# A change to a kernel

A Trainium2 kernel in raw Bass. Each change is traced through the code before it is run; then its result is given, and at the end why.

## The inputs

From the reference program:

~~~python
D_MODEL = 1024
BATCH = 1
SEQ = 1024
DEPTH = 2
PLE_DIM = 256
MIX_WIDTH = D_MODEL
N_EVEN = (DEPTH + 1) // 2
N_ODD = DEPTH // 2
DEEPNORM_ALPHA = (2.0 * DEPTH) ** 0.25
DEEPNORM_BETA = (8.0 * DEPTH) ** -0.25
LN_EPS = 1e-5
RMS_EPS = 1e-6
DN_HEADS = 4
DN_DK = 128
DN_DV = 128
DN_WIDTH = DN_HEADS * DN_DV
DN_QKV = 2 * DN_HEADS * DN_DK + DN_WIDTH
DN_AB = 4 * DN_HEADS
DN_CONV = 5
DN_CHUNK = 64
RK_HEADS = 8
RK_HEAD = 64
RK_WIDTH = RK_HEADS * RK_HEAD
RK_DECAY_LORA = 64
RK_ICLR_LORA = 64
RK_SHIFT = 3 * RK_WIDTH + 2 * RK_DECAY_LORA + RK_ICLR_LORA
RK_GN_EPS = 64e-5
EVEN_SPLITS = [DN_QKV, DN_QKV + DN_AB, DN_QKV + DN_AB + DN_WIDTH, DN_QKV + DN_AB + DN_WIDTH + RK_SHIFT]
EVEN_IN = DN_QKV + DN_AB + DN_WIDTH + RK_SHIFT + RK_WIDTH
RK_SPLITS = [RK_WIDTH, 2 * RK_WIDTH, 3 * RK_WIDTH, 3 * RK_WIDTH + RK_DECAY_LORA, 3 * RK_WIDTH + 2 * RK_DECAY_LORA]
HY_WIDTH = MIX_WIDTH
HY_ORDER = 2
HY_SHORT = 3
HY_EMB = 33
HY_FILTER_WIDTH = 64
HY_TARGET = 1e-2
def setup_inputs(seed=0):
    out = dict(first_inputs(seed))
    for name, value in second_inputs(seed + 1).items():
        if name != "x":
            out[name + "_2"] = value
    return out
def setup_inputs(seed=0):
    import zlib
    import numpy as np
    out = dict(_drawn_inputs(seed))
    spreads = {}
    factors = {'dn_norm': 8.0,
     'rk_w2': 8.0,
     'rk_a0': 8.0,
     'rk_a2': 2.967,
     'rk_k_k': 8.0,
     'rk_k_a': 8.0,
     'rk_r_k': 4.063,
     'rk_ln_w': 8.0,
     'rk_ln_b': 8.0,
     'hy_conv_b': 8.0,
     'hy_ffn_w1': 5.451,
     'hy_ffn_b1': 8.0,
     'hy_ffn_w2': 5.875,
     'hy_ffn_b2': 8.0,
     'hy_ffn_w3': 5.767,
     'hy_ffn_b3': 8.0,
     'hy_ffn_freq': 8.0,
     'hy_ffn_out': 5.511,
     'hy_deltas': 8.0,
     'ple_norm': 4.399,
     'ada_b_2': 3.422,
     'norm1_gain_2': 8.0,
     'mla_q_a_gain_2': 8.0,
     'mla_w_q_b_2': 3.943,
     'mla_kv_a_gain_2': 8.0,
     'mla_q_gain_2': 8.0,
     'mla_k_gain_2': 8.0,
     'nsa_q_gain_2': 8.0,
     'nsa_kc_gain_2': 8.0,
     'nsa_ks_gain_2': 8.0,
     'nsa_kw_gain_2': 8.0,
     'cmp_pos_k_2': 8.0,
     'cmp_w1_k_2': 5.369,
     'cmp_w2_k_2': 5.106,
     'cmp_pos_v_2': 8.0,
     'norm2_gain_2': 8.0}
    for name, (base, spread) in spreads.items():
        noise = np.random.default_rng([zlib.crc32(name.encode()), seed]).standard_normal(out[name].shape)
        drawn = base * np.exp(spread * noise) if base else spread * noise
        out[name] = jnp.asarray(drawn.astype(out[name].dtype))
    for name, factor in factors.items():
        out[name] = (out[name] * factor).astype(out[name].dtype)
    return out
~~~

## The kernel

This version passes the check below. Parts that the changes do not touch are left out, as marked.

~~~python
from contextlib import ExitStack
import numpy as np
import concourse.bass as bass
from concourse import mybir
F32 = mybir.dt.float32
I32 = mybir.dt.int32
F32R = mybir.dt.float32r
BF16 = mybir.dt.bfloat16
ALU = mybir.AluOpType
ACT = mybir.ActivationFunctionType
AX = mybir.AxisListType
ds = bass.ds
T = 1024
D = 1024
P = 128
# ... lines 16 to 27 left out
class Stage:
    def __init__(self, nc, tag):
        self.nc, self.tag, self.sems, self.ctx = nc, tag, [], ExitStack()
    def sb(self, name, shape, dt=F32):
        return self.ctx.enter_context(self.nc.sbuf_tensor(f"{self.tag}_{name}", shape, dt))
    def sb2(self, name, shape):
        with self.nc.sbuf_tensor(f"{self.tag}_{name}_plain", shape, F32) as plain:
# ... lines 35 to 38 left out
    def sem(self, name):
        self.sems.append(self.nc.alloc_semaphore(name=f"{self.tag}_{name}"))
# ... lines 41 to 50 left out
class Kept:
    def __init__(self, nc, name, tiles, split=False):
# ... lines 53 to 55 left out
        if split:
            self.hi = make("_hi")
            with nc.sbuf_tensor(f"kept_{name}_lo_plain", [P, tiles, T], F32) as plain:
# ... lines 59 to 64 left out
    def tile_at(self, n):
        return self.t[:, n, :]
    def free(self):
        self.ctx.close()
class Following:
    def __init__(self, nc, tag, wt):
        self.ctx = ExitStack()
        self.ring = self.ctx.enter_context(nc.sbuf_tensor(f"{tag}_ring", [P, 2, 8, P], F32))
        self.w_in = [nc.alloc_semaphore(name=f"{tag}_first_w{u}") for u in range(2)]
        self.stored = nc.alloc_semaphore(name=f"{tag}_given_stored")
# ... lines 75 to 77 left out
class SecondNorm:
    def __init__(self, nc, gains, first_w):
        self.ctx = ExitStack()
        sb = lambda name, *shape: self.ctx.enter_context(nc.sbuf_tensor(f"second_{name}", list(shape), F32))
        self.h, self.ident, self.gain = sb("h", P, 8, T), sb("ident", P, P), sb("gain", P, 2, 8)
        self.inv, self.raw = sb("inv", P, 8), sb("raw", P, 8, P)
        self.gain_in, self.w_in, self.stored = (nc.alloc_semaphore(name=f"second_{n}") for n in ("gain_in", "w_in", "stored"))
# ... lines 85 to 151 left out
class Modulation(Beside):
    KT = 8
    def __init__(self, st, a, dst, lo, hi, per_turn, room=None):
        self.NB = per_turn
        self.a, self.dst, self.lo, self.count = a, dst, lo, hi - lo
# ... lines 157 to 160 left out
        self.mod = st.sb("mod", [P, 64])
# ... lines 162 to 173 left out
    def sync_last(self, sp):
        sp.wait_ge(self.vec, 3)
        for lo, n in ((self.lo, self.count), (48 + 8 * self.part, 8)):
            sp.dma_start(self.dst[:, lo:lo + n], self.mod[:, lo:lo + n]).then_inc(self.stored, 16)
# ... lines 178 to 213 left out
class RopeTables(Beside):
    start = 0
    def __init__(self, st, a, c, dst, room=None):
        self.a, self.consts, self.dst = a, c, dst
# ... lines 218 to 245 left out
    def scalar_turn(self, act, i):
# ... lines 247 to 252 left out
        act.dma_start(self.dst[ds(i, 1)].rearrange("a p t -> (a p) t"), self.z[:, :]).then_inc(self.stored, 16)
# ... lines 254 to 288 left out
def linear(nc, tag, srcs, kt, wt, nt, dst, kind="copy", side=(), side_row=(0, 0), col=None, width=T,
# ... lines 290 to 293 left out
    with Stage(nc, tag) as st:
# ... lines 295 to 318 left out
        def out(i, u):
            if kept_out:
                return dst.tile(i if pair else 2 * i + u)
# ... lines 322 to 332 left out
        with nc.Block(no_gpsimd_drain=True) as block:
# ... lines 334 to 440 left out
            def _(act):
# ... lines 442 to 450 left out
                def turn_(i):
                    for u in range(2):
# ... lines 453 to 462 left out
                        if not kept_out and (not pair or u == 1):
# ... lines 464 to 466 left out
                            act.dma_start(rows(dst, r), os[:, v, :]).then_inc(stored[v], 16)
# ... lines 468 to 471 left out
def norm(nc, tag, src, kt, dst, scale, bias, eps, average, centre=False, gains=None):
    with Stage(nc, tag) as st:
# ... lines 474 to 485 left out
        pm = st.ps("mean", [P, 2, H2])
# ... lines 487 to 494 left out
        with nc.Block(no_gpsimd_drain=True) as block:
            @block.sync
            def _(sp):
# ... lines 498 to 502 left out
                if not kept_out:
                    for k in range(kt):
                        sp.wait_ge(out_ready, k + 1)
                        sp.dma_start(rows(dst, k * P), y[:, k, :]).then_inc(stored, 16)
# ... lines 507 to 542 left out
            def _(dve):
                if centre:
                    dve.wait_ge(mean_done, 1)
                    for k in range(kt):
                        dve.tensor_tensor(y[:, k, :], x[:, k, :], flat(pm), ALU.subtract).then_inc(centred, 1)
# ... lines 548 to 558 left out
                if parts_out:
                    for k in range(kt):
                        dve.wait_ge(out_ready, k + 1)
                        upper(dve, dst.hi[:, k, :], y[:, k, :]).then_inc(upper_done, 1)
                        dve.wait_ge(upper_done, k + 1)
                        lower(dve, dst.lo[:, k, :], y[:, k, :], dst.hi[:, k, :]).then_inc(lower_done, 1)
def linear_conv(nc, tag, x, wt, nt, taps, w, dst, bias=False, silu=False, l2=None, shift=False,
# ... lines 566 to 569 left out
    with Stage(nc, tag) as st:
# ... lines 571 to 601 left out
        with nc.Block(no_gpsimd_drain=True) as block:
# ... lines 603 to 739 left out
            def _(pool):
                with pool.Fori(0, turns) as i:
                    extra.gpsimd_turn(pool, i)
                    for u in range(2):
                        pool.wait_ge(ready[u], per * i + per)
                        pool.dma_start(rows(dst, (2 * i + u) * P), last[:, u, :]).then_inc(stored[u], 16)
# ... lines 746 to 751 left out
def delta_net(nc, tag, qkv, ab, a_log, dt_bias, consts, dst):
    NCH = T // P
# ... lines 754 to 756 left out
    with Stage(nc, tag) as st:
# ... lines 758 to 762 left out
        lc = st.sb("lc", [P, 2, NCH, 4])
# ... lines 764 to 767 left out
        const_in, gate, gate_act, gate_t, zeroed = (
            st.sem(n) for n in ("const_in", "gate", "gate_act", "gate_t", "zeroed"))
# ... lines 770 to 793 left out
        with nc.Block(no_gpsimd_drain=True) as block_:
# ... lines 795 to 1005 left out
            def _(act):
# ... lines 1007 to 1009 left out
                act.wait_ge(gate, 3)
                act.activation(ge[:, :], ga[:, :], ACT.Exp, scale=-1.0).then_inc(gate_act, 1)
                act.wait_ge(gate, 4)
# ... lines 1013 to 1047 left out
                def store(d, k):
# ... lines 1049 to 1054 left out
                    act.dma_start(tiled(dst[d])[:, :, chunk(d, k) * P:chunk(d, k) * P + P], b["o"][:, :, :]).then_inc(s["stored"], 16)
# ... lines 1056 to 1093 left out
            def _(pe):
                pe.wait_ge(gate, 6)
# ... lines 1096 to 1100 left out
                pe.wait_ge(gate, 7)
# ... lines 1102 to 1105 left out
                pe.wait_ge(gate, 8)
# ... lines 1107 to 1289 left out
RH = 64
RPAIRS = 4
RCH = T // RH
def front(nc, tag, x, fill, wt, a, c, qkv, s_rk, gates, decayed, shared, last_decay):
# ... lines 1294 to 1318 left out
    with Stage(nc, tag) as st:
# ... lines 1320 to 1365 left out
        with nc.Block(no_gpsimd_drain=True) as block:
# ... lines 1367 to 1531 left out
            def _(act):
# ... lines 1533 to 1562 left out
                def exponentials(u, d):
                    before, upto, after = ((exc[0], cum[0], tot[0]) if d == 0 else (tot[1], cum[1], exc[1]))
# ... lines 1565 to 1754 left out
def rwkv(nc, tag, decayed, shared, last_decay, consts, early, yk, early_in, prefetch):
# ... lines 1756 to 1759 left out
    with Stage(nc, tag) as st:
# ... lines 1761 to 1790 left out
        with nc.Block(no_gpsimd_drain=True) as block:
            @block.sync
            def _(sp):
# ... lines 1794 to 1809 left out
                for d in range(2):
                    sp.wait_ge(per[d]["y_out"], RCH - GROUP)
# ... lines 1812 to 1825 left out
            def _(pe):
# ... lines 1827 to 1864 left out
                def read_state(d, k):
# ... lines 1866 to 1869 left out
                    pe.wait_ge(s["g_ready"], min(k + 2, RCH))
# ... lines 1871 to 2024 left out
def mixer_outputs(nc, tag, mix, early, yk, early_in, early_count, gates, shared, c, dn_cols, rk_cols):
# ... lines 2026 to 2029 left out
    before = [sum(rk[:j]) for j in range(NT + 1)]
    place = [{0: (14, 15, 16, 17), 1: (12, 13, 18, 19), 2: (0, 1, 2, 3), 3: (4, 5, 6, 7)}[t] if r else (3 * t, 3 * t + 1, 3 * t + 2)
             for r, t in zip(rk, tile)]
    with Stage(nc, tag) as st:
# ... lines 2034 to 2051 left out
        def gate(j):
# ... lines 2053 to 2060 left out
        with nc.Block(no_gpsimd_drain=True) as block:
# ... lines 2062 to 2129 left out
            def _(act):
                def silu(j):
                    if rk[j]:
                        act.wait_ge(loaded[tile[j]], 16 * (2 if tile[j] == 1 else 4))
                    act.activation(gate(j), gate(j), ACT.Silu).then_inc(silu_done, 1)
# ... lines 2135 to 2154 left out
                def top(j):
                    act.wait_ge(out, j + 1)
                    act.activation(mix.hi[:, k_of(j), :].bitcast(F32R), result(j), ACT.Copy).then_inc(upper_m, 1)
# ... lines 2158 to 2175 left out
            def _(dve):
# ... lines 2177 to 2188 left out
                def norm_rk(j):
# ... lines 2190 to 2205 left out
                    dve.tensor_tensor(v, v, gate(j), ALU.mult).then_inc(out, 1)
                def norm_dn(j):
# ... lines 2208 to 2214 left out
                    dve.tensor_tensor(y, y, gate(j), ALU.mult).then_inc(out, 1)
                def low(j):
                    dve.wait_ge(upper_m, j + 1)
                    lower(dve, mix.lo[:, k_of(j), :], result(j), mix.hi[:, k_of(j), :]).then_inc(lower_m, 1)
# ... lines 2219 to 2226 left out
                for j in range(NT):
# ... lines 2228 to 2233 left out
                    if j:
                        low(j - 1)
                    if j + 2 < NT:
                        invert(j + 2)
                low(NT - 1)
def reduce_angle(dve, ch, z, n, shift=0.0):
    ch(dve.tensor_scalar(n, z, 1 / TWO_PI, shift, ALU.mult, ALU.add))
    ch(dve.tensor_scalar(n, n, MAGIC, None, ALU.add))
    ch(dve.tensor_scalar(n, n, MAGIC, None, ALU.subtract))
    for part in (PI_1, PI_2, PI_3):
# ... lines 2244 to 2250 stand in the diff
        room = lambda n, count: held.t[:, n:n + count, :]
        raw_w, w_hi, w_lo = after.ring, st.sb("w_hi", [P, 2, 8, P]), st.sb("w_lo", [P, 2, 8, P])
        raw, acc, hid, z = room(8, 8), room(0, 2), held.tile_at(5), held.tile_at(6)
        pre = st.sb("pre", [P, 2, T + 2])
        wc = st.sb("taps", [P, NT, TAPS + 1])
        feats, w1, w23 = held.t[0:33, 2, :], st.sb("w1", [33, 2, HW]), st.sb("w23", [HW, 2, 2, HW])
        cw, wo = st.sb("cols", [P, 4]), room(3, 2).rearrange("p n (f c) -> p (n f) c", c=H2)
        delta, times = room(16, 4).rearrange("p n (f c) -> p n f c", f=2), st.sb("times", [P, 2, 8])
        s_out, d_out = (held.tile_at(n).rearrange("p (f c) -> p f c", f=2) for n in (7, 20))
# ... lines 2260 to 2281 left out
        modulation = Modulation(st, a, mod, 0, 16, 8, room=(raw.rearrange("p n (k m) -> p n k m", m=P),
                                                          room(5, 2).rearrange("p n (k m) -> p (n k) m", m=P)))
        tables = RopeTables(st, a, c, rope, room=[held.tile_at(n) for n in (16, 17, 18)])
        with nc.Block(no_gpsimd_drain=True) as block:
            @block.sync
            def _(sp):
                sp.wait_ge(after.w_in[0], 16)
# ... lines 2289 to 2296 left out
                for j in range(NU):
                    q, k, u = j // PER_Q, j % PER_Q, j % 2
                    sp.wait_ge(plus, j + 1)
                    sp.dma_start(pm[q, 0, k * P:(k + 1) * P, :], s_out[:, u, :]).then_inc(s_stored[u], 16)
                    sp.wait_ge(minus, j + 1)
                    sp.dma_start(pm[q, 1, k * P:(k + 1) * P, :], d_out[:, u, :]).then_inc(d_stored[u], 16)
                    if k == 3 and q:
                        sp.wait_ge(nvec, 2 * q)
                        sp.dma_start(inv_norm[q - 1], nrm[:, :]).then_inc(nstored, 16)
# ... lines 2306 to 2311 stand in the diff
                    sp.wait_ge(s_stored[u], 16 * NU // 2)
                    sp.wait_ge(d_stored[u], 16 * NU // 2)
                sp.wait_ge(nstored, 64)
                sp.wait_ge(after.stored, 128)
                modulation.sync_last(sp)
                tables.sync_last(sp)
            @block.gpsimd
            def _(pool):
                def load(n):
                    pool.wait_ge(w_lower[n % 2], n // 2)
                    pool.dma_start(raw_w[:, n % 2, :, :], after.wt(n)).then_inc(w_in[n % 2], 16)
                def sums(j):
                    u = j % 2
                    own = total[j // PER_Q % 2]
                    if j % PER_Q == 0:
                        pool.wait_ge(lower_x, 8)
                        pool.wait_ge(after.stored, 128)
# ... lines 2329 to 2341 left out
                for n in range(NW):
                    for j in units_at(n):
                        sums(j)
                    if n < NT:
                        pool.wait_ge(tap, TAPS * n + TAPS)
                        pool.dma_start(rows(dst, n * P), acc[:, n % 2, :]).then_inc(stored[n % 2], 16)
                    else:
                        pool.wait_ge(pre_in, n + 1)
                        pool.dma_start(rows(gate, (n - NT) * P), acc[:, n % 2, :]).then_inc(stored[n % 2], 16)
# ... lines 2351 to 2412 left out
            def _(act):
                for k in range(8):
                    act.activation(x.hi[:, k, :].bitcast(F32R), raw[:, k, :], ACT.Copy).then_inc(upper_x, 1)
                def envelope(j):
                    q, k, u = j // PER_Q, j % PER_Q, j % 2
                    if j == 0:
# ... lines 2419 to 2422 left out
                        act.wait_ge(after.stored, 128)
# ... lines 2424 to 2452 left out
            def _(dve):
                def divide(n):
                    u = n % 2
                    whole = lambda t: t[:, u, :, :].rearrange("p k m -> p (k m)")
                    dve.wait_ge(*((after.w_in[u], 16) if n < 2 else (w_in[u], 16 * (n // 2))))
# ... lines 2458 to 2461 left out
                def layer(l, ch):
                    dve.wait_ge(net, l + 1)
                    dve.wait_ge(net_done, l)
                    if l == 0:
                        dve.wait_ge(lower_x, 8)
                        dve.wait_ge(after.stored, 128)
# ... lines 2468 to 2536 left out
def turn(nc, tag, src, c, dst, tables=()):
    with Stage(nc, tag) as st:
# ... lines 2539 to 2543 left out
        with nc.Block(no_gpsimd_drain=True) as block:
# ... lines 2545 to 2574 left out
            def _(act):
                with act.Fori(0, 4) as i:
                    for u in range(2):
                        act.wait_ge(copied[u], i + 1)
                        act.dma_start(dst.rearrange("(j p) c -> p j c", p=P)[:, :, ds((2 * i + u) * P, P)],
# ... lines 2580 to 2588 left out
        return self.n
    def wait(self, n):
        self.eng.wait_ge(self.sem, n)
def conv_order():
    h, u = lambda i: [(i, "h_even"), (i, "h_odd")], lambda i: [(i, "u_even"), (i, "u_odd")]
    out = h(0) + [(0, "turn"), (1, "turn"), (0, "u_even"), (2, "turn"), (3, "turn"), (0, "u_odd")] + h(1) + u(1)
    for q in range(3):
# ... lines 2596 to 2606 stand in the diff
        e, o, hp, hm, up, um = (st.sb(n, [P, 2, 2, H2]) for n in ("e", "o", "hp", "hm", "up", "um"))
# ... lines 2608 to 2614 stand in the diff
        first_in = [st.sem(f"first_in{n}") for n in range(4)]
        col_in, ident_in, gt_in, product, taken, turned, copied, half_used, vec, skipped, gated, used_x, used_g, done = (
            st.sem(n) for n in ("col_in", "ident_in", "gt_in", "product", "taken", "turned", "copied", "half_used", "vec", "skipped",
                                "gated", "used_x", "used_g", "done"))
        late_x, late_gate = ([st.sem(f"{n}{k}") for k in range(4)] for n in ("late_x", "late_gate"))
        late = lambda room, ct: room[:, 2 * (ct - 12):2 * (ct - 12) + 2, :].rearrange("p a h -> p (a h)")
# ... lines 2621 to 2624 left out
        def room(sem_wait, name):
            n = at[name]
            if n < 2:
                return
            last = order[n - 2]
            if last[1] == "turn":
                sem_wait(turned, 2 * (last[0] + 1))
            else:
                sem_wait(taken, len([x for x in order[:n - 1] if x[1] != "turn"]))
        with nc.Block(no_gpsimd_drain=True) as block:
            combined = []
            @block.vector
            def _(dve):
# ... lines 2638 to 2645 left out
                def even(name):
# ... lines 2647 to 2662 left out
                def signal(name):
# ... lines 2664 to 2686 left out
                    if following < len(order) and order[following][1] == "h_even":
                        even(order[following])
# ... lines 2689 to 2722 left out
                def result(name):
                    q = name[0]
                    dve.wait_ge(product, at[name] + 1)
                    for s in range(2):
# ... lines 2727 to 2729 left out
                        y = vc[:, ct % 2, :]
# ... lines 2731 to 2740 left out
                        if ct < 8:
                            tt(y, y, xg[:, ct % 2, :], ALU.mult).then_inc(done, 1)
                            dve.wait_ge(done, ct + 1)
                            dve.sem_inc(used_x, 1)
                        else:
                            n = t(tt(y, y, xg[:, 0, :] if ct < 12 else late(p, ct), ALU.mult))
# ... lines 2747 to 2749 left out
                            tt(y, y, xg[:, 1, :] if ct < 12 else late(m, ct), ALU.mult).then_inc(done, 1)
                            dve.wait_ge(done, ct + 1)
                            dve.sem_inc(used_g, 1)
                steps = {"h_even": even, "u_even": even, "h_odd": spectrum, "u_odd": signal, "back0": result, "back1": result}
# ... lines 2754 to 2757 left out
            def _(sp):
                def spectra_half(q, n):
                    part = slice(4 * n, 4 * n + 4)
                    sp.dma_start(p[:, part, :], tiled(pm[q, 0])[:, part, :]).then_inc(pm_in[n], 16)
                    sp.dma_start(m[:, part, :], tiled(pm[q, 1])[:, part, :]).then_inc(pm_in[n], 16)
                def own(ct):
# ... lines 2764 to 2767 left out
                    sp.dma_start(vc[:, ct % 2, :], rows(v_ch if ct < 8 else z, ct % 8 * P)).then_inc(vc_in[ct % 2], 16)
                def others(ct):
                    if ct < 8:
                        sp.wait_ge(used_x, max(ct - 1, 0))
                        sp.dma_start(xg[:, ct % 2, :], rows(x1, ct * P)).then_inc(x_in[ct % 2], 16)
                    else:
                        sp.wait_ge(used_x, ct)
                        sp.dma_start(xg[:, 0, :], rows(x2, (ct - 8) * P)).then_inc(x_in[0], 16)
                        sp.wait_ge(used_g, ct - 8)
                        sp.dma_start(xg[:, 1, :], rows(gate, (ct - 8) * P)).then_inc(gt_in, 16)
                def last_others(ct):
                    sp.wait_ge(product, at[(7, "h_odd")] + 1)
                    sp.dma_start(late(p, ct), rows(x2, (ct - 8) * P)).then_inc(late_x[ct - 12], 16)
                    sp.dma_start(late(m, ct), rows(gate, (ct - 8) * P)).then_inc(late_gate[ct - 12], 16)
# ... lines 2782 to 2790 stand in the diff
                for ct in range(8):
                    sp.dma_start(first[:, ct, :], rows(v_ch, ct * P)).then_inc(first_in[ct // 2], 16)
                sp.dma_start(tabi[:, :, :, :, :], c["idft"]).then_inc(tab_in[3], 16)
                for n in range(2):
                    sp.dma_start(sk[:, n, :], skips[n]).then_inc(col_in, 16)
                sp.dma_start(nrm[:, :, :], inv_norm.rearrange("q p c -> p q c")).then_inc(col_in, 16)
# ... lines 2797 to 2825 left out
                        own(ct + 2)
                for u in range(2):
                    sp.wait_ge(stored[u], 128)
            @block.tensor
            def _(pe):
                def forward(name):
                    i, g = name
# ... lines 2833 to 2839 stand in the diff
                    else:
                        pe.wait_ge(turned, 4 * q + 4)
                    room(pe.wait_ge, name)
                    cos, sin = (lambda n: tab[:, 0, n, col]), (lambda n: tab[:, 1, n, col])
                    minus_cos, minus_sin = (lambda n: tabn[:, 0, n - 6, col]), (lambda n: tabn[:, 1, n - 6, col])
                    if g == "h_odd":
                        sums = [[(cos, n, left) for n in (4, 5, 6, 7)], [(sin, n, right) for n in (4, 5, 6, 7)],
                                [(sin, 4, left), (sin, 5, left), (minus_sin, 6, left), (minus_sin, 7, left)],
                                [(cos, 4, right), (cos, 5, right), (minus_cos, 6, right), (minus_cos, 7, right)]]
                    else:
                        b = 0 if even else 4
# ... lines 2851 to 2855 left out
                def back(name):
                    q, g = name
                    out = bank(name)
                    room(pe.wait_ge, name)
                    pe.wait_ge(tab_in[3], 16)
                    for s in range(2):
                        ct = 2 * int(g[-1]) + s
                        for r in range(4):
                            pe.wait_ge(vec, combined[q][r])
                            for n in range(4):
                                kind, f = n % 2, n // 2
                                mm = pe.matmul(out[:, 2 * s + r // 2, r % 2 * 256:r % 2 * 256 + 256],
                                               zz[:, r, kind, f, ct * P:(ct + 1) * P], tabi[:, kind, f, r, :],
                                               start=(n == 0), stop=(n == 3))
                    mm.then_inc(product, 1)
                def turn(name):
                    k, out = name[0], bank(name)
                    room(pe.wait_ge, name)
# ... lines 2874 to 2878 left out
                    for s in range(2):
                        x = (first[:, 2 * k + s, :] if k < 4 else vc[:, s, :]).rearrange("p (j t r) -> p r j t", r=4, t=P)
# ... lines 2881 to 2886 left out
            def _(act):
                def own(ct):
                    act.wait_ge(vc_in[ct % 2], 16 * (ct // 2) + 16)
                    act.wait_ge(col_in, 48)
                    act.activation(vc[:, ct % 2, :], vc[:, ct % 2, :], ACT.Copy, scale=sk[:, ct // 8, ct % 8:ct % 8 + 1]).then_inc(skipped, 1)
                def opened(ct):
# ... lines 2893 to 2895 left out
                    elif ct >= 8:
                        act.wait_ge(gt_in, 16 * (ct - 7))
                        act.activation(xg[:, 1, :], xg[:, 1, :], ACT.Silu).then_inc(gated, 1)
# ... lines 2899 to 2919 left out
def hyena_constants():
# ... lines 2921 to 2933 left out
    dft = np.stack([np.cos(angle), np.sin(angle)], 0)
    turned = np.outer(np.pi * (2 * np.arange(256) + 1) / 2048, np.concatenate([np.arange(r, T, 4) for r in range(4)]))
    idft = np.stack([np.cos(turned), np.sin(turned)], 0) / 1024
    lay = lambda m: m.reshape(m.shape[0], -1, P, 256).transpose(2, 0, 1, 3)
    return {"feats": feats.T, "times": times.reshape(8, P, 2).transpose(1, 2, 0),
            "dft": lay(dft).astype(f), "dft_minus": lay(-dft[:, 768:]).astype(f),
            "idft": idft.reshape(2, 2, P, 4, 256).transpose(2, 0, 1, 3, 4).astype(f)}
def hyena_layout(a):
    g = lambda n: np.asarray(a[n])[0]
    o = {"hy_w1": g("hy_ffn_w1"), "hy_w23": np.stack([g("hy_ffn_w2"), g("hy_ffn_w3")], 1),
         "hy_cols": np.stack([g("hy_ffn_b1"), g("hy_ffn_b2"), g("hy_ffn_b3"), g("hy_ffn_freq")], 1)}
    quarters = lambda w: w.reshape(-1, 2, 2, 2, 512).transpose(0, 1, 3, 2, 4)
    o["hy_out"] = quarters(g("hy_ffn_out")).reshape(64, 4, 2, 512)
    o["hy_deltas"] = quarters(g("hy_deltas").reshape(1, -1)).reshape(4, 2, 512)
    conv = np.concatenate([g("hy_conv_w"), g("hy_conv_b")[None]], 0)
    o["hy_conv"] = conv.T.reshape(24, P, 4).transpose(1, 0, 2)
# ... lines 2950 to 2959 stand in the diff
NCMP = 63
SCALE_M, SCALE_N = 96 ** -0.5, 64 ** -0.5
def prep_slots():
    order = [("n", j) for j in range(6)] + [("head", 0), ("kc", 0), ("vc", 0), ("vs", 0), ("vw", 0)]
    order += [("cq", i) for i in range(6)] + [("ckv", i) for i in range(2)]
    merge = 0
# ... lines 2966 to 2985 left out
def projections(nc, tag, ahead, a, c, mod, rope, outs):
# ... lines 2987 to 2989 left out
    W_TILE = {"n": (8, 9, 10, 11, 14, 16), "head": (34,), "kc": (12,), "vc": (13,), "vs": (15,), "vw": (17,),
# ... lines 2991 to 2997 left out
    PB = [("n", j) for j in range(6)] + ["mod", "gates", "vs", "vw", "ckv"] + [("q", j) for j in range(6)] + [("k", j) for j in range(6)]
    user = {name: n for n, name in enumerate(PB)}
    filled = {name: n for n, name in enumerate(m for m in PB if m != "ckv")}
    RING = ["kc", "vc", "gates", "vs", "vw"] + [s for s, (kind, _) in enumerate(SLOTS) if kind in ("merge", "vm")]
# ... lines 3002 to 3010 left out
    with Stage(nc, tag) as st:
# ... lines 3012 to 3021 left out
        mo = st.sb("mod", [P, 40])
# ... lines 3023 to 3033 left out
        pm, pb = st.ps("mean", [P, 2, H2]), st.ps("pb", [P, 2, H2])
        flat = lambda t: t.rearrange("p h t -> p (h t)")
        blocks = pb[:, :, :].rearrange("p h (b c) -> p (h b) c", c=P)
        const_in, tab_in, w_in, upper_done, lower_done, prod, evac, squared, head_done = (
            st.sem(n) for n in ("const_in", "tab_in", "w_in", "upper_done", "lower_done", "prod", "evac", "squared", "head_done"))
# ... lines 3039 to 3049 left out
        with nc.Block(no_gpsimd_drain=True) as block:
            @block.sync
            def _(sp):
# ... lines 3053 to 3069 left out
                for n in range(2):
                    sp.dma_start(cs[:, n, :], rope[2 + n]).then_inc(tab_in, 16)
                load(2)
                for s in range(NS):
# ... lines 3074 to 3080 left out
                    if s == 8:
                        sp.wait_ge(roped, 6)
                        for n in range(2):
                            sp.dma_start(cs[:, n, :], rope[n]).then_inc(tab_in, 16)
# ... lines 3085 to 3101 left out
                sp.dma_start(mod[:, 16:48], mo[:, 0:32]).then_inc(mod_stored, 16)
                sp.dma_start(mod[:, 56:64], mo[:, 32:40]).then_inc(mod_stored, 16)
# ... lines 3104 to 3106 left out
            def _(pe):
# ... lines 3108 to 3159 left out
                def beside(s, k):
# ... lines 3161 to 3166 left out
                    if s == 12 and k == 6:
                        pe.wait_ge(pb_used, user["mod"])
# ... lines 3169 to 3274 left out
            def _(dve):
# ... lines 3276 to 3290 left out
                def turn_rows(n, out, by_cos_, rows_, swaps, tables):
                    dve.wait_ge(tab_in, tables)
# ... lines 3293 to 3325 left out
                def mod_finish():
                    ch = Chain(dve, mod_vec)
                    dve.wait_ge(pb_done, filled["mod"] + 1)
                    dve.tensor_tensor(mo[:, 0:32], pb[:, 0, 0:32], mb[:, 16:48], ALU.add).then_inc(pb_used, 1)
                    dve.wait_ge(pb_used, user["mod"] + 1)
# ... lines 3331 to 3356 left out
                for s, (kind, i) in enumerate(SLOTS):
# ... lines 3358 to 3378 left out
                    if s == 14:
                        dve.wait_ge(tab_in, 64)
# ... lines 3381 to 3415 left out
            def _(pool):
# ... lines 3417 to 3421 left out
                def by_cosine(out, src, tables):
                    pool.wait_ge(tab_in, tables)
                    pool.tensor_tensor(out, src, cs[:, 0, :], ALU.mult).then_inc(by_cos, 1)
                def ring_store(name, dst, width=T):
# ... lines 3426 to 3429 left out
                    pool.dma_start(dst, src).then_inc(ring_stored[n % 2], 16)
# ... lines 3431 to 3433 left out
                for s, (kind, i) in enumerate(SLOTS):
# ... lines 3435 to 3454 left out
                    for n in {8: (0, 1), 9: (2, 3), 10: (4, 5)}.get(s, ()):
                        pool.wait_ge(pb_used, user[("n", n)] + 1)
                        dst = rows(outs["qn"], P * n) if n < 4 else rows(outs["ksw"], P * (n - 4))
                        pool.dma_start(dst, x[:, n, :]).then_inc(n_stored, 16)
# ... lines 3459 to 3465 left out
                    for group, n in {33: (("q", 0), ("q", 1)), 35: (("q", 2), ("q", 3)), 37: (("q", 4), ("q", 5)),
                                     41: (("k", 0), ("k", 1)), 43: (("k", 2), ("k", 3)), 45: (("k", 4), ("k", 5))}.get(s, ()):
                        pool.wait_ge(pb_used, user[(group, n)] + 1)
                        dst = outs[group + "m"]
                        if n < 4:
                            src = x[:, n, :] if group == "q" else kx[n]
                            for h in range(2):
                                pool.dma_start(rows(dst, P * (2 * n + h), 64), src[64 * h:64 * h + 64, :]).then_inc(qk_stored, 16)
                        else:
                            src = x[:, n, :] if group == "q" else kp[n - 4]
                            for h in range(4):
                                pool.dma_start(rows(dst, P * (4 * (n - 4) + h) + 64, 32), src[32 * h:32 * h + 32, :]).then_inc(qk_stored, 16)
# ... lines 3478 to 3491 left out
def nsa_attention(nc, tag, share, qn, ksw, vs, vw, sel, pct, vc, gates, c, dst):
# ... lines 3493 to 3517 left out
    with Stage(nc, tag) as st:
# ... lines 3519 to 3522 left out
        pc, vcb = [st.sb(f"pct{g}", [NCMP, QB, 4 * P]) for g in range(2)], st.sb("vc", [NCMP, 2, 64])
# ... lines 3524 to 3546 left out
        with nc.Block(no_gpsimd_drain=True) as block:
            @block.gpsimd
            def _(pool):
# ... lines 3550 to 3553 left out
                for g in range(2):
# ... lines 3555 to 3558 left out
                    pool.dma_start(vcb[:, g, :], vc[:, g, :]).then_inc(cmp_in[g], 16)
# ... lines 3560 to 3676 left out
            def _(dve):
# ... lines 3678 to 3713 left out
                def normalise(u, x, s):
                    g, b, _, _, _ = units[u]
                    n = 2 * u + x
                    gate = gt[:, b, 12 * g + 1 + x:12 * g + 12:3].unsqueeze(2)
# ... lines 3718 to 3720 left out
                    dve.tensor_tensor(rs[:, x, :].unsqueeze(2), rs[:, x, :].unsqueeze(2), gate, ALU.mult).then_inc(gated, 1)
# ... lines 3722 to 3787 left out
class AttentionShare:
    def __init__(self, nc):
        self.ctx = ExitStack()
        enter = self.ctx.enter_context
        self.room = enter(nc.sbuf_tensor("att_room", [P, 2, 16, 256], F32))
# ... lines 3793 to 3795 left out
        self.early_in = [nc.alloc_semaphore(name=f"att_early_in{h}") for h in range(2)]
# ... lines 3797 to 3809 left out
def mla_select(nc, tag, share, ksw, qm, km, vm, c, dst, qn, gates, k_src, v_src, a, table, vc_dst, pct_dst, sel_dst):
# ... lines 3811 to 3831 left out
    with Stage(nc, tag) as st:
# ... lines 3833 to 3877 left out
        with nc.Block(no_gpsimd_drain=True) as block:
            @block.sync
            def _(sp):
# ... lines 3881 to 3916 left out
                for u in range(NU):
# ... lines 3918 to 3923 left out
                    sp.dma_start(rows(dst, 64 * units[u][0], 64)[:, cols], ob[:, u % 2, :]).then_inc(stored[u % 2], 16)
# ... lines 3925 to 4271 left out
def closing(nc, tag, o_mla, o_nsa, merge, h, x2, low, out, a, c, mod):
# ... lines 4273 to 4280 left out
    with Stage(nc, tag) as st:
# ... lines 4282 to 4291 left out
        pm, pbias = st.ps("mean", [P, 2, H2]), st.ps("bias_ps", [P, H2])
# ... lines 4293 to 4306 left out
        with nc.Block(no_gpsimd_drain=True) as block:
# ... lines 4308 to 4436 left out
            def _(dve):
# ... lines 4438 to 4463 left out
                for s, (kind, n) in enumerate(SLOTS):
# ... lines 4465 to 4476 left out
                    elif kind == "wo":
# ... lines 4478 to 4492 left out
                        if n == 7:
                            dve.wait_ge(summed, 8)
                            dve.tensor_scalar(side[:, 0, :], flat(pm[:, :, :]), RMS_EPS, None, ALU.add).then_inc(root, 1)
# ... lines 4496 to 4536 left out
            def _(pool):
# ... lines 4538 to 4551 left out
                for s, (kind, n) in enumerate(SLOTS):
                    if kind == "wo":
                        pool.wait_ge(x2_made, n + 1)
                        pool.dma_start(rows(x2, P * n), yb[:, n % 2, :]).then_inc(x2_stored[n % 2], 16)
                    if s + 1 < NS and SLOTS[s + 1][0] == "gu":
                        tap(s + 1)
                    if kind == "dn":
                        pool.wait_ge(dn_made, n + 1)
                        dst = low if n < 8 else out
                        pool.dma_start(rows(dst, P * (n % 8)), yb[:, n % 2, :]).then_inc(dn_stored[n % 2], 16)
# ... lines 4562 to 4605 left out
def attention_layout(a):
# ... lines 4607 to 4614 left out
    cq, ckv, kpe, qn, kc, vc, ks, vs, kw, vw, gate, gm, gn = parts
# ... lines 4616 to 4638 left out
def second_block(nc, a, c, dram, h, ahead, mod, rope, out):
# ... lines 4640 to 4646 left out
    vc, pct, sel = dram("vc", NCMP, 2, 64), dram("pct", 2, QB, NCMP, 4 * P), dram("sel", 2, P, QB, 16)
    o_nsa, o_mla = dram("o_nsa", 512, T), dram("o_mla", 512, T)
    share = AttentionShare(nc)
    mla_select(nc, "mla", share, ksw, qm, km, vm, c, o_mla, qn, gates, kv_raw[0:P], kv_raw[P:2 * P], a, rope[2:4], vc, pct, sel)
    nsa_attention(nc, "nsa", share, qn, ksw, vs, vw, sel, pct, vc, gates, c, o_nsa)
    share.free()
    x2, low = dram("x2", D, T), dram("low", D, T)
    closing(nc, "tail", o_mla, o_nsa, merge, h, x2, low, out, a, c, mod)
# ... lines 4655 to 4683 left out
def first_layout(a):
# ... lines 4685 to 4688 left out
    qkv, ab, gate, rk, rgate = np.split(w, [1536, 1552, 2064, 3792], axis=1)
    ev = np.concatenate([qkv, rk, ab, np.zeros((D, 48), np.float32), gate, rgate], axis=1)
# ... lines 4691 to 4725 left out
def build(nc, a, out):
    c = {k[2:]: v for k, v in a.items() if k.startswith("c_")}
    def dram(name, *shape):
        return nc.dram_tensor(f"s_{name}", shape, F32, kind="Internal").ap()
    mod, rope = dram("mod", P, 64), dram("rope", 4, P, T)
    h, ahead = first_block(nc, a, c, dram, mod, rope)
    second_block(nc, a, c, dram, h, ahead, mod, rope, out)
def first_block(nc, a, c, dram, mod, rope):
    s_rk, qkv, gates = dram("s_rk", 14 * P, T), dram("qkv", 12 * P, T), dram("gates1", 8 * P, T)
    o_dn = [dram(f"o_dn{d}", 512, T) for d in range(2)]
    decayed, shared = [dram(f"decayed{d}", 6, 512, T) for d in range(2)], dram("rk_shared", 3, 512, T)
    with nc.sbuf_tensor("last_decay", [P, 2, RPAIRS, RCH], F32) as last_decay:
        x = Kept(nc, "x", 8, split=True)
        front(nc, "front", x, a["xT"], lambda n: a["even_w"][n], a, c, qkv, s_rk, gates, decayed, shared, last_decay)
        x.free()
        delta_net(nc, "dn", qkv, s_rk[13 * P + 64:13 * P + 80], a["dn_a_log"], a["dn_dt_bias"], c, o_dn)
        held = Kept(nc, "held", 22)
        early, yk = held.t[:, 0:14, :], held.t[:, 14:22, :].rearrange("p (d k) t -> p d k t", d=2)
        early_in = nc.alloc_semaphore(name="early_in")
        prefetch = mixer_prefetch(o_dn, gates, shared)
        rwkv(nc, "rk", decayed, shared, last_decay, c, early, yk, early_in, prefetch)
        mix = Kept(nc, "mix", 8, split=True)
# ... lines 4748 to 4760 stand in the diff
    KT = 8
    wt = lambda name, m: a[f"{name}{n}"][ds(m, 1)].rearrange("a p k m -> (a p) k m")
    h = dram(f"h{n}", D, T)
    with Stage(nc, f"be{n}") as st:
        avg, ident = st.sb("avg", [P, P]), ahead.ident if ahead else st.sb("ident", [P, P])
        ln_g, ln_b, ple_g = (st.sb(m, [P, KT]) for m in ("ln_g", "ln_b", "ple_g"))
        if held:
            hi, lo, e_sq = mix.hi, mix.lo, mix.lo_plain
        else:
            hi, lo, e_sq = ahead.hn.hi, ahead.hn.lo, ahead.hn.lo_plain
        if held:
            res, e, side, sq = (held.t[:, lo_:lo_ + n_, :] for lo_, n_ in ((0, KT), (KT, KT), (2 * KT, 2), (2 * KT + 2, 2)))
            acc = held.tile_at(2 * KT + 4)
# ... lines 4774 to 4776 left out
        X0 = 0 if held else KT
        w = after.ring if after else st.sb("w", [P, 2, KT, P])
# ... lines 4779 to 4781 left out
        ps, pm = st.ps("ps", [P, 2, 2, H2]), st.ps("pm", [P, 2, H2])
# ... lines 4783 to 4786 left out
        stored = (after or ahead).stored
        h_squared, h_summed, h_total, h_root, h_inv = (st.sem(m) for m in ("h_squared", "h_summed", "h_total", "h_root", "h_inv"))
        (w_upper, w_lower, upper_x, lower_x, upper_p, lower_p, prod, wo_out, summed, mean_done, centred, y_squared, e_squared, y_added,
         e_summed, ln_summed, ln_root, ln_inv, ln_spread, turned, e_out, rm_root, rm_inv, rm_spread, scaled, gate, mixed, h_ready) = (
            st.sem(m) for m in (
                "w_upper", "w_lower", "upper_x", "lower_x", "upper_p", "lower_p", "prod", "wo_out", "summed", "mean_done", "centred",
                "y_squared", "e_squared", "y_added", "e_summed", "ln_summed", "ln_root", "ln_inv", "ln_spread", "turned", "e_out",
                "rm_root", "rm_inv", "rm_spread", "scaled", "gate", "mixed", "h_ready"))
# ... lines 4795 to 4798 left out
        with nc.Block(no_gpsimd_drain=True) as block:
            @block.sync
            def _(sp):
# ... lines 4802 to 4822 left out
                for m in range(8):
# ... lines 4824 to 4827 left out
                    elif after and m < 6:
                        sp.wait_ge(w_lower, 19 + m)
                        sp.dma_start(w[:, m % 2, :, :], after.wt(m % 2)).then_inc(after.w_in[m % 2], 16)
# ... lines 4831 to 4835 left out
            def _(pe):
                def product(g, after=None):
# ... lines 4838 to 4844 left out
                    elif g >= 18:
                        pe.wait_ge(gate, g - 17)
# ... lines 4847 to 4909 left out
            def _(act):
                if not held:
                    for k in range(KT):
                        act.dma_start(res[:, k, :], tiled(mix)[:, k, :]).then_inc(mix_in[k], 16)
# ... lines 4914 to 4948 left out
                for m in range(8):
# ... lines 4950 to 4952 left out
                    act.activation(sq[:, m % 2, :], flat(ps[:, m % 2, :, :]), ACT.Sigmoid).then_inc(gate, 1)
# ... lines 4954 to 4961 left out
            def _(dve):
                def divide(g):
# ... lines 4964 to 4967 left out
                    raw, top, low = (t[:, u, 0:depth(g), :].rearrange("p k m -> p (k m)") for t in (w, w_hi, w_lo))
                    upper(dve, top, raw).then_inc(w_upper, 1)
                    dve.wait_ge(w_upper, g + 1)
                    lower(dve, low, raw, top).then_inc(w_lower, 1)
# ... lines 4972 to 4994 left out
                for k in range(KT):
                    dve.tensor_tensor(res[:, k, :], res[:, k, :], flat(pm[:, :, :]), ALU.subtract).then_inc(centred, 1)
# ... lines 4997 to 5034 left out
                for m in range(8):
                    dve.tensor_tensor(e[:, m, :], e[:, m, :], flat(pm[:, :, :]), ALU.mult).then_inc(scaled, 1)
                    dve.wait_ge(scaled, m + 1)
                    dve.wait_ge(gate, m + 1)
# ... lines 5039 to 5062 left out
~~~

## The check

Each version is built for the chip and then run in the instruction-level simulator with its race detector on. The run must end, and the outputs must be finite and agree with the reference within bounds. A version can fail by a data race, a semaphore race, a deadlock, NaN or inf, wrong values, a read of memory that it has not written, or a refusal by the build. The simulator fills memory that was never written with NaN and refuses most reads of bytes that still belong to an earlier tile.

## Change 1, to the kernel above

~~~diff
--- before.py
+++ after.py
@@ -2244,7 +2244,7 @@
         ch(dve.scalar_tensor_tensor(z, n, -part, z, ALU.mult, ALU.add))
     ch(dve.tensor_scalar(z, z, TWO_PI * shift, None, ALU.add))
     ch(dve.tensor_scalar(z, z, PI_BELOW, -PI_BELOW, ALU.min, ALU.max))
-def hyena_project(nc, tag, x, held, after, w, dst, gate, a, c, pm, inv_norm, mod, rope):
+def hyena_project(nc, tag, x, held, after, w, dst, gate, a, c, pm, inv_norm, mod, rope, tab_early):
     NT, NW, TAPS, HW = 24, 32, 3, 64
     NU, PER_Q, FIRST = 32, 8, 6
     with Stage(nc, tag) as st:
@@ -2306,6 +2306,8 @@
                 sp.wait_ge(nvec, 8)
                 sp.dma_start(inv_norm[3], nrm[:, :]).then_inc(nstored, 16)
                 sp.wait_ge(env_done, NU)
+                sp.dma_start(room(2, 2), c["dft"][:, 0, :, :].rearrange("p n m -> p (n m)").rearrange("p (k t) -> p k t", t=T)).then_inc(tab_early, 16)
+                sp.dma_start(held.tile_at(4), c["dft"][:, 1, 0:4, :].rearrange("p n m -> p (n m)")).then_inc(tab_early, 16)
                 modulation.sync_first(sp)
                 tables.sync_first(sp)
                 for u in range(2):
@@ -2596,11 +2598,12 @@
         i, turns = 2 * q + 2, [(4 + 2 * q, "turn"), (5 + 2 * q, "turn")] if q < 2 else [None, None]
         out += h(i) + [(q, "back0"), (i, "u_even"), turns[0], (q, "back1"), (i, "u_odd")] + h(i + 1) + [(i + 1, "u_even"), turns[1], (i + 1, "u_odd")]
     return [x for x in out if x] + [(3, "back0"), (3, "back1")]
-def long_convs(nc, tag, v_ch, pm, inv_norm, skips, x1, x2, gate, c, z, mix):
+def long_convs(nc, tag, v_ch, pm, inv_norm, skips, x1, x2, gate, c, z, mix, tab_early):
     order = conv_order()
     at = {name: n for n, name in enumerate(order)}
     copies = [name for name in order if name[1] in ("h_even", "u_even", "u_odd")]
     with Stage(nc, tag) as st:
+        xg = st.sb("xg", [P, 2, T])
         tab, tabn, tabi = st.sb("dft", [P, 2, 8, 256]), st.sb("dft_minus", [P, 2, 2, 256]), st.sb("idft", [P, 2, 2, 4, 256])
         p, m = (st.sb(n, [P, 8, H2]) for n in ("p", "m"))
         v = [st.sb(f"v{n}", [P, 8, H2]) for n in range(2)]
@@ -2608,7 +2611,7 @@
         zz = st.sb("zz", [P, 4, 2, 2, H2])
         first = zz[:, :, :, :, :].rearrange("p r k f c -> p (r k f c)").rearrange("p (n t) -> p n t", t=T)
         half = st.sb("half", [P, 2, 2, H2])
-        vc, xg = st.sb("vc", [P, 2, T]), st.sb("xg", [P, 2, T])
+        vc = st.sb("vc", [P, 2, T])
         nrm, sk, ident = st.sb("nrm", [P, 4, 4]), st.sb("skip", [P, 2, 8]), st.sb("ident", [P, P])
         ps = [st.ps(f"ps{n}", [P, 4, H2]) for n in range(2)]
         pm_in, tab_in = [st.sem(f"pm_in{n}") for n in range(2)], [st.sem(f"tab_in{n}") for n in range(4)]
@@ -2782,9 +2785,8 @@
                 def result(ct):
                     sp.wait_ge(done, ct + 1)
                     sp.dma_start(rows(z if ct < 8 else mix, ct % 8 * P), vc[:, ct % 2, :]).then_inc(stored[ct % 2], 16)
-                sp.dma_start(tab[:, :, 0:4, :], c["dft"][:, :, 0:4, :]).then_inc(tab_in[0], 16)
                 spectra_half(0, 0)
-                sp.dma_start(tab[:, :, 4:8, :], c["dft"][:, :, 4:8, :]).then_inc(tab_in[1], 16)
+                sp.dma_start(tab[:, 1, 4:8, :], c["dft"][:, 1, 4:8, :]).then_inc(tab_in[1], 16)
                 sp.dma_start(tabn[:, :, :, :], c["dft_minus"]).then_inc(tab_in[2], 16)
                 spectra_half(0, 1)
                 sp.dma_start(ident[:, :], c["ident"]).then_inc(ident_in, 16)
@@ -2833,7 +2835,8 @@
                     q, col = i // 2, slice(i % 2 * P, i % 2 * P + P)
                     out = bank(name)
                     even, left, right = g.endswith("even"), p if g[0] == "h" else v[q % 2], m if g[0] == "h" else v[q % 2]
-                    for n in (0,) if even else (1, 2):
+                    pe.wait_ge(tab_early, 32)
+                    for n in () if even else (1, 2):
                         pe.wait_ge(tab_in[n], 16)
                     if g[0] == "h":
                         pe.wait_ge(pm_in[0 if even else 1], 32 * q + 32)
@@ -2950,10 +2953,10 @@
     o["hy_skip"] = g("hy_skip").reshape(2, 8, P).transpose(0, 2, 1)
     o["odd_w"] = g("odd_w_in").reshape(8, P, 32, P).transpose(2, 1, 0, 3)
     return o
-def hyena_block(nc, a, c, dram, xv, gate, pm, inv_norm):
+def hyena_block(nc, a, c, dram, xv, gate, pm, inv_norm, tab_early):
     x1, x2, v = xv[0:D], xv[D:2 * D], xv[2 * D:3 * D]
     z, mix = (dram(n, D, T) for n in ("z", "mix1"))
-    long_convs(nc, "lc", v, pm, inv_norm, a["hy_skip"], x1, x2, gate, c, z, mix)
+    long_convs(nc, "lc", v, pm, inv_norm, a["hy_skip"], x1, x2, gate, c, z, mix, tab_early)
     return mix
 ROPE_THETA = 500000.0
 QB = T // P
@@ -4748,13 +4751,14 @@
         mixer_outputs(nc, "mo", mix, early, yk, early_in, 16 * len(prefetch), gates, shared, c, a["dn_cols"], a["rk_out_cols"])
         after = Following(nc, "oproj", lambda n: a["odd_w"][n])
         h = block_end(nc, a, c, dram, 0, a["xT"], mix, held, after)
+        tab_early = nc.alloc_semaphore(name="tab_early")
         xv, gate = dram("xv", 24 * P, T), dram("gate2", 8 * P, T)
         pm, inv_norm = dram("pm", 4, 2, T, H2), dram("inv_norm", 4, P, 4)
-        hyena_project(nc, "oproj", mix, held, after, a["hy_conv"], xv, gate, a, c, pm, inv_norm, mod, rope)
+        hyena_project(nc, "oproj", mix, held, after, a["hy_conv"], xv, gate, a, c, pm, inv_norm, mod, rope, tab_early)
         after.free()
         mix.free()
         held.free()
-    mix = hyena_block(nc, a, c, dram, xv, gate, pm, inv_norm)
+    mix = hyena_block(nc, a, c, dram, xv, gate, pm, inv_norm, tab_early)
     ahead = SecondNorm(nc, (mod[:, 48:56], mod[:, 0:8]), a["w_in2"][8])
     return block_end(nc, a, c, dram, 1, h, mix, ahead=ahead), ahead
 def block_end(nc, a, c, dram, n, x, mix, held=None, after=None, ahead=None):
~~~

### Trace

1. The diff, in order.
   - `hyena_project` takes `tab_early`.
   - Its sync queue gains two DMAs after `env_done`: both cosine halves into `room(2, 2)`, and sine n 0..3 into `held.tile_at(4)`. Each adds 16 to `tab_early`.
   - `long_convs` takes `tab_early` and allocates `xg` first, before `tab`. `xg` leaves its place beside `vc`.
   - The DMA for `tab[:, :, 0:4, :]` goes. The one for n 4..7 shrinks to the sine plane.
   - The tensor engine's `forward` waits `tab_early` 32, and no longer waits `tab_in[0]`.
   - `hyena_block` and `first_block` pass the semaphore, allocated after `block_end(..., 0, ...)`.

2. Shapes of the new DMAs. `lay(dft)` turns [2,1024,256] into [P,2,8,256]. Plane 0 is 8*256 = 2048 floats per partition, viewed as two rows of 1024, and `room(2, 2)` is [P,2,1024]. The sine slice is 4*256 = 1024 floats, one tile. Source and destination are SBUF and DRAM in float32, and a sync-queue DMA may do this. The shapes match.

3. Is the destination free when the new DMAs start? Tile 2 carries `feats`, and tiles 3 and 4 carry `wo`. `acc` is `room(0, 2)`, so tiles 0 and 1. `hid`, `z` and `s_out` are tiles 5, 6 and 7. The modulation room is `raw`, tiles 8 to 15, with tiles 5 and 6, and the rope room is tiles 16 to 18. The DMAs follow `sp.wait_ge(env_done, NU)`, the end of all 32 envelopes, and the sync queue's waits for `plus` and `minus` up to 32, which lie downstream of the filter network and its output product. The network lines are left out. Nothing printed uses tiles 2 to 4 after that point.

4. Count of the wait. Two DMAs of 16 give 32, and `pe.wait_ge(tab_early, 32)` is met only when both have fully landed. The semaphore is not a Stage semaphore, and no printed line clears it. For "h_odd" the waits are `tab_in[1]` and `tab_in[2]`, which cover sine 4..7 and the minus table. The count is sound.

5. Who writes `tab`'s bytes under that name? Nobody writes cosine 0..7 or sine 0..3 as `tab`. The change relies on `tab` landing on the addresses of held tiles 2 to 4. The two places therefore need to be computed.

6. Let B be the lowest free byte before `first_block` allocates. `with nc.sbuf_tensor("last_decay", [P, 2, RPAIRS, RCH], F32)` is open first. RPAIRS is 4 and RCH = 1024 // 64 = 16, so it takes 2*4*16*4 = 512 bytes. `x` and the `dn` stage come and go. `held` is entered while `last_decay` is still open, so it starts at B+512. The reuse of an exited `plain` tensor's place in `Kept` fits an allocator that gives out the place just given back.

7. Held tiles are 4096 bytes each.
   - Tile 2 starts at B+512+8192 = B+8704.
   - Tile 4 starts at B+512+16384 = B+16896 and ends at B+20992.

   The call `mix = hyena_block(...)` is dedented out of the `with`, so `last_decay` has closed as well.

8. In stage "lc" the first tensor is `xg`, 2*1024*4 = 8192 bytes, at B..B+8192. `tab` is 2*8*256*4 = 16384 bytes, at B+8192..B+24576.
   - Cosine plane: B+8192..B+16384.
   - Sine 0..3: B+16384..B+20480.
   - Sine 4..7: B+20480..B+24576.

9. Do they coincide? The early cosine data occupies B+8704..B+16896, while `tab` reads it from B+8192. Every element is displaced by 512 bytes, which is 128 floats. The moved `xg` makes up for tiles 0 and 1 exactly, but not for the 512 bytes of `last_decay`. The first 512 bytes of `tab`, cosine n = 0 and columns 0..127, are the tail of held tile 1, old `acc` data. `cos(0)` with `col` 0..127 therefore takes leftovers, and with `col` 128..255 it takes what belongs to columns 0..127. The first forward product is already built from the wrong table.

10. Second effect of the displacement. The early sine DMA writes B+16896..B+20992. The stage's own `sp.dma_start(tab[:, 1, 4:8, :], ...)` writes B+20480..B+24576. They overlap in B+20480..B+20992, 512 bytes per partition, with different data: the tail of sine n = 3 against the head of sine n = 4.

11. Is that pair ordered? In `hyena_project`, the sync queue after the new DMAs waits `s_stored`, `d_stored`, `nstored`, `after.stored` and the modulation and table stores, never `tab_early`. In `long_convs` the sync queue issues `spectra_half(0, 0)` and then this DMA. The only wait on `tab_early` is on the tensor engine. Both DMAs are issued from sync, but the Trainium skill's DMA page says completion is not FIFO per issuing engine and that the same engine or queue does not order two DMAs, only the completion semaphore does. The end of a block waits for engines, and no printed line there waits for this DMA. The two writes may be unordered.

12. Would the overlap exist without the displacement? With tile 4 at `tab`'s sine plane it would end at B+20480, exactly where sine 4..7 starts. The conflict comes wholly from the 512 bytes.

13. The moved `xg`. It now lies at the old place of `last_decay` and most of held tiles 0 and 1. The stores from `acc` are semaphored on `stored`, and gpsimd's final waits for them are left out. `vc`, `p`, `m` and `late(p, ct)` keep their names and waits. `xg` only moves within the stage, so the total is unchanged and space is not in question.

14. The removed `tab_in[0]` wait. Even groups now depend on `tab_early` alone for cosine and sine 0..3. Were the addresses right, the wait of 32 would close that.

15. Weighing. Two faults share one cause, `held` lying 512 bytes above the stage's base. The pair of writes on B+20480..B+20992, if unordered, is met first, when the sync queue issues the sine 4..7 load at the start of "lc". The displaced table, with stale bytes at its head, is read only afterwards by the tensor engine. It would give finite wrong results or a refused stale read if the overlap went unreported. The forecast is a failure, with the race most likely reported first and wrong values the next candidate.

Verdict before the run: it fails with a data race (chance of passing: 6 in 100).

### Result

The version read memory that it had not written, or went out of bounds.

~~~text
RuntimeError: Attempt to read data for sbuf tensor lc_dft (id: 209) accessed memory that's potentially conflicting with
  - kept_held (line 54, 
~~~

## Trying a fix

The refused read names `lc_dft`, the stage tensor behind `tab`; the bytes belong to `kept_held`, made at line 54 in `Kept`. The message is cut there. The new DMAs write through `room(2, 2)` and `held.tile_at(4)`, but `forward` reads through `tab`. Equal addresses alone would not change that owner. Removing the load of `tab[:, :, 0:4, :]` exposed it. Step 9's 512 bytes are also real: `last_decay` puts tile 2 at B+8704, while `tab` starts at B+8192. A repair needs one tensor handle for writer and reader, and a reserved place common to both stages. `Kept` already uses handles beyond their `with`, as `mix.lo_plain` shows. Putting the 512-byte `ident` before `xg` aligns the reservation at no space cost, and step 10's overlap ends too.

~~~diff
--- before.py
+++ after.py
@@ -2245,5 +2245,5 @@
     ch(dve.tensor_scalar(z, z, TWO_PI * shift, None, ALU.add))
     ch(dve.tensor_scalar(z, z, PI_BELOW, -PI_BELOW, ALU.min, ALU.max))
-def hyena_project(nc, tag, x, held, after, w, dst, gate, a, c, pm, inv_norm, mod, rope, tab_early):
+def hyena_project(nc, tag, x, held, after, w, dst, gate, a, c, pm, inv_norm, mod, rope, tab_early, dft_tab):
     NT, NW, TAPS, HW = 24, 32, 3, 64
     NU, PER_Q, FIRST = 32, 8, 6
@@ -2307,6 +2307,6 @@
                 sp.dma_start(inv_norm[3], nrm[:, :]).then_inc(nstored, 16)
                 sp.wait_ge(env_done, NU)
-                sp.dma_start(room(2, 2), c["dft"][:, 0, :, :].rearrange("p n m -> p (n m)").rearrange("p (k t) -> p k t", t=T)).then_inc(tab_early, 16)
-                sp.dma_start(held.tile_at(4), c["dft"][:, 1, 0:4, :].rearrange("p n m -> p (n m)")).then_inc(tab_early, 16)
+                sp.dma_start(dft_tab[:, 0, :, :], c["dft"][:, 0, :, :]).then_inc(tab_early, 16)
+                sp.dma_start(dft_tab[:, 1, 0:4, :], c["dft"][:, 1, 0:4, :]).then_inc(tab_early, 16)
                 modulation.sync_first(sp)
                 tables.sync_first(sp)
@@ -2599,11 +2599,13 @@
         out += h(i) + [(q, "back0"), (i, "u_even"), turns[0], (q, "back1"), (i, "u_odd")] + h(i + 1) + [(i + 1, "u_even"), turns[1], (i + 1, "u_odd")]
     return [x for x in out if x] + [(3, "back0"), (3, "back1")]
-def long_convs(nc, tag, v_ch, pm, inv_norm, skips, x1, x2, gate, c, z, mix, tab_early):
+def long_convs(nc, tag, v_ch, pm, inv_norm, skips, x1, x2, gate, c, z, mix, tab_early, tab):
     order = conv_order()
     at = {name: n for n, name in enumerate(order)}
     copies = [name for name in order if name[1] in ("h_even", "u_even", "u_odd")]
     with Stage(nc, tag) as st:
+        ident = st.sb("ident", [P, P])
         xg = st.sb("xg", [P, 2, T])
-        tab, tabn, tabi = st.sb("dft", [P, 2, 8, 256]), st.sb("dft_minus", [P, 2, 2, 256]), st.sb("idft", [P, 2, 2, 4, 256])
+        st.sb("dft", [P, 2, 8, 256])
+        tabn, tabi = st.sb("dft_minus", [P, 2, 2, 256]), st.sb("idft", [P, 2, 2, 4, 256])
         p, m = (st.sb(n, [P, 8, H2]) for n in ("p", "m"))
         v = [st.sb(f"v{n}", [P, 8, H2]) for n in range(2)]
@@ -2613,5 +2615,5 @@
         half = st.sb("half", [P, 2, 2, H2])
         vc = st.sb("vc", [P, 2, T])
-        nrm, sk, ident = st.sb("nrm", [P, 4, 4]), st.sb("skip", [P, 2, 8]), st.sb("ident", [P, P])
+        nrm, sk = st.sb("nrm", [P, 4, 4]), st.sb("skip", [P, 2, 8])
         ps = [st.ps(f"ps{n}", [P, 4, H2]) for n in range(2)]
         pm_in, tab_in = [st.sem(f"pm_in{n}") for n in range(2)], [st.sem(f"tab_in{n}") for n in range(4)]
@@ -2954,8 +2956,8 @@
     o["odd_w"] = g("odd_w_in").reshape(8, P, 32, P).transpose(2, 1, 0, 3)
     return o
-def hyena_block(nc, a, c, dram, xv, gate, pm, inv_norm, tab_early):
+def hyena_block(nc, a, c, dram, xv, gate, pm, inv_norm, tab_early, dft_tab):
     x1, x2, v = xv[0:D], xv[D:2 * D], xv[2 * D:3 * D]
     z, mix = (dram(n, D, T) for n in ("z", "mix1"))
-    long_convs(nc, "lc", v, pm, inv_norm, a["hy_skip"], x1, x2, gate, c, z, mix, tab_early)
+    long_convs(nc, "lc", v, pm, inv_norm, a["hy_skip"], x1, x2, gate, c, z, mix, tab_early, dft_tab)
     return mix
 ROPE_THETA = 500000.0
@@ -4743,4 +4745,7 @@
         x.free()
         delta_net(nc, "dn", qkv, s_rk[13 * P + 64:13 * P + 80], a["dn_a_log"], a["dn_dt_bias"], c, o_dn)
+        with nc.sbuf_tensor("dft_lead", [P, 2, T], F32):
+            with nc.sbuf_tensor("dft_early", [P, 2, 8, 256], F32) as dft_tab:
+                pass
         held = Kept(nc, "held", 22)
         early, yk = held.t[:, 0:14, :], held.t[:, 14:22, :].rearrange("p (d k) t -> p d k t", d=2)
@@ -4755,9 +4760,9 @@
         xv, gate = dram("xv", 24 * P, T), dram("gate2", 8 * P, T)
         pm, inv_norm = dram("pm", 4, 2, T, H2), dram("inv_norm", 4, P, 4)
-        hyena_project(nc, "oproj", mix, held, after, a["hy_conv"], xv, gate, a, c, pm, inv_norm, mod, rope, tab_early)
+        hyena_project(nc, "oproj", mix, held, after, a["hy_conv"], xv, gate, a, c, pm, inv_norm, mod, rope, tab_early, dft_tab)
         after.free()
         mix.free()
         held.free()
-    mix = hyena_block(nc, a, c, dram, xv, gate, pm, inv_norm, tab_early)
+    mix = hyena_block(nc, a, c, dram, xv, gate, pm, inv_norm, tab_early, dft_tab)
     ahead = SecondNorm(nc, (mod[:, 48:56], mod[:, 0:8]), a["w_in2"][8])
     return block_end(nc, a, c, dram, 1, h, mix, ahead=ahead), ahead
~~~

`dft_early` is placed from B+8704 to B+25088. Its early 12288 bytes cover tiles 2 to 4, and the reserved `lc_dft` matches it. Writer and reader share one handle, and the count remains 32. The sine 4..7 load becomes disjoint. No stage space is added. The remaining risks are an allocator that does not return the same place, hidden use of tiles 2 to 4, or a stricter rule for a closed handle. A pass is more likely than not. Chance of passing: 76 in 100.

The patched version passed the check.

The run confirms that one handle for writer and reader, over a place reserved in both stages, clears the refusal; it was not run on a chip. The patch cures the fault and keeps both early DMAs, the dropped load and every wait, giving up no overlap. No run tested moving `ident` without the shared handle, so neither half is proven alone. That tiles 2 to 4 are idle after `env_done` rests partly on left-out lines.

## Why change 1 failed

The deciding rule is the check's own: most reads of bytes that still belong to an earlier tile are refused, `forward`'s read of `tab` here among them, and that holds whatever the schedule or the semaphore counts. Before the change the stage's own two loads wrote all of cosine and sine through `tab`, and `forward` waited `tab_in[0]` for the even groups and `tab_in[1]` and `tab_in[2]` for the odd ones, so writer and reader shared a handle and the base address of the stage did not matter.

A chip checks no names, but by this layout arithmetic it would multiply by a table shifted by 128 floats, with stale data at its head: harm, not run.

The trace in hindsight. Step 5 asked who writes the bytes and found "Nobody writes cosine 0..7 or sine 0..3 as `tab`", then treated this as an address question only. The check's stated rule already decided it. Step 14, "Were the addresses right, the wait of 32 would close that", is false for the same reason, and step 12 removes only the overlap, not the refusal.

Step 15 ranked a possible race above this certain refusal and made the refusal depend on the overlap going unreported. The displacement in steps 6 to 10 recounts correctly. A race in step 11 was not what the run reported; whether left-out waits order the pair is not printed. The patched version lacks the overlap: sine 0..3 ends at B+20992, where sine 4..7 starts.

To carry over. When data is preloaded into a tensor that will be freed and read later under another tensor's name, check first that writer and reader use one handle, then add up both base addresses, including small tensors open at one allocation and closed at the other.
